# A change to a kernel

A Trainium2 kernel in Tile. Each change is traced through the code before it is run; then its result is given, and at the end why.

## The inputs

From the reference program:

~~~python
D_MODEL = 1024
BATCH = 1
SEQ = 1024
DEPTH = 1
DEC_BATCH = 1
DEC_SEQ = 1024
PAST_LEN = 128
HEAD_DIM = 64
N_HEADS = 8
N_KV = 2
GROUP = N_HEADS // N_KV
ATT_WIDTH = N_HEADS * HEAD_DIM
KV_WIDTH = N_KV * HEAD_DIM
GM_HEADS = 8
GM_HD = 64
GM_WIDTH = GM_HEADS * GM_HD
MIX_WIDTH = ATT_WIDTH + GM_WIDTH
IN_WIDTH = ATT_WIDTH + 2 * KV_WIDTH + 2 * GM_WIDTH
BLK = 128
WINDOW = 128
CHUNK = 128
N_BUCKETS = 32
MAX_DIST = 128
D_FF = int(math.ceil(8 * D_MODEL / 3 / 256) * 256)
EPS = 1e-6
NEG = -1e30
kernel_name = "hymba_style_window_gqa_gmlp_encoder"
_drawn_inputs = setup_inputs
def setup_inputs(seed: int = 0) -> dict:
    key = jax.random.key(seed)
    ks = jax.random.split(key, 20)
    f = jnp.float32
    nrm = lambda k, shape, s: jax.random.normal(k, shape, f) * s
    L = DEPTH
    return {
        "x_prompt": nrm(ks[0], (BATCH, SEQ, D_MODEL), 1.0),
        "x_sample": nrm(ks[1], (DEC_BATCH, DEC_SEQ, D_MODEL), 1.0),
        "rel_bias_table": nrm(ks[2], (N_BUCKETS, N_HEADS), 0.5),
        "norm1": 1.0 + nrm(ks[3], (L, D_MODEL), 0.05),
        "w_in": nrm(ks[4], (L, D_MODEL, IN_WIDTH), D_MODEL ** -0.5),
        "q_gain": 1.0 + nrm(ks[5], (L, HEAD_DIM), 0.05),
        "k_gain": 1.0 + nrm(ks[6], (L, HEAD_DIM), 0.05),
        "sink": nrm(ks[7], (L, N_HEADS), 0.5),
        "v_gain": 1.0 + nrm(ks[8], (L, GM_WIDTH), 0.05),
        "w_s": nrm(ks[9], (L, GM_HEADS, CHUNK, CHUNK), CHUNK ** -0.5),
        "b_s": 1.0 + nrm(ks[10], (L, GM_HEADS, CHUNK), 0.1),
        "attn_out_gain": 1.0 + nrm(ks[11], (L, ATT_WIDTH), 0.05),
        "gmlp_out_gain": 1.0 + nrm(ks[12], (L, GM_WIDTH), 0.05),
        "w_o": nrm(ks[13], (L, MIX_WIDTH, D_MODEL), MIX_WIDTH ** -0.5),
        "norm2": 1.0 + nrm(ks[14], (L, D_MODEL), 0.05),
        "w_gate": nrm(ks[15], (L, D_MODEL, D_FF), D_MODEL ** -0.5),
        "w_up": nrm(ks[16], (L, D_MODEL, D_FF), D_MODEL ** -0.5),
        "w_down": nrm(ks[17], (L, D_FF, D_MODEL), D_FF ** -0.5),
    }
def setup_inputs(seed=0):
    import zlib
    import numpy as np
    out = dict(_drawn_inputs(seed))
    spreads = {}
    factors = {'sink': 64.0, 'v_gain': 3.129, 'b_s': 3.565}
    for name, (base, spread) in spreads.items():
        noise = np.random.default_rng([zlib.crc32(name.encode()), seed]).standard_normal(out[name].shape)
        drawn = base * np.exp(spread * noise) if base else spread * noise
        out[name] = __import__('jax').numpy.asarray(drawn.astype(out[name].dtype))
    for name, factor in factors.items():
        out[name] = (out[name] * factor).astype(out[name].dtype)
    return out
~~~

## The kernel

This version passes the check below. Parts that the changes do not touch are left out, as marked.

~~~python
import math
from contextlib import ExitStack
import concourse.bass as bass
import concourse.tile as tile
from concourse import mybir
from concourse.masks import make_identity
from concourse._compat import with_exitstack
F32 = mybir.dt.float32
F32R = mybir.dt.float32r
F16 = mybir.dt.float16
AF = mybir.ActivationFunctionType
ALU = mybir.AluOpType
AX = mybir.AxisListType
P = 128
D = 1024
KD = D // P
NT = 16
TS = 8
NH = 8
NKV = 2
HD = 64
AW = 512
GW = 512
NF = 22
EPS = 1e-6
NEG = -1e30
SINK_CLAMP = 80.0
SQRT_2_PI = math.sqrt(2.0 / math.pi)
GROUP = 4
NFILL = 3
PT_L = (0, 3)
PG = 1
MIX_UP = 256.0
WO2_AT = (7, 10, 11, 13)
WO_LD = (5, 7, 10, 11)
WO_AT = (6, 8, 11, 12)
WO_NORM = 16384.0
H_NORM = 256.0
W_NORM = 16384.0
A_NORM = 16384.0
AT = dict(
    loadx=-43.881, xhi=-33.043, xlo=-30.276, rsum=-29.644, rpow=-29.313, proj=-23.505, pstep=0.544, evac=0.058, qksum=-15.892,
    scale=-12.631, turnq=-12.312, hi=-10.517, lo=-7.619, sc=0.192, tr=3.624, trd=4.116, pv=2.327, ex=2.811,
    norm=6.71, norm2=11.259, finish=17.507, finish_pow=17.97, finish2=40.676, gmf=-26.818, gmstep=2.858, ld_gv=-5.686, st1=1.728,
    ld_gu=21.124, sp_gv=-2.88, sp_gu=25.516, gvstep=0.02, gustep=0.288, st2=11.369,
)
DT = dict(
    mx0=-13.949, mx1=-11.679, xr0=-11.199, xr1=-7.545, ta=-5.743, tb=-3.638, tc=1.886, nu=8.268, nt=8.797, h0=10.459,
    p0=13, h1=14.83, p1=15.401, raw0=45.957, raw1=54.748, prep=52.704, preps=0.249, tl=57.369, tls=0.412, tk=58.051,
    tks=0.597, ul=64.811, uls=0.974, uk=67.481, uks=0.956,
)
TW = {
    ("A", 0): 0.425, ("A", 1): -0.02, ("A", 2): -0.026, ("A", 3): -0.012, ("A", 4): 0.017, ("A", 5): 0.003,
    ("A", 7): 0.01, ("A", 9): 0.05, ("A", 10): 0.101, ("A", 11): 0.139, ("A", 12): 0.255, ("A", 13): 0.366,
    ("A", 14): -0.112, ("A", 15): 0.09, ("Q", 0): -0.49, ("Q", 1): -0.405, ("Q", 2): -0.405, ("Q", 3): -0.393,
    ("Q", 4): -0.149, ("Q", 5): -0.094, ("Q", 6): -0.269, ("Q", 7): 0.195, ("Q", 8): -0.509, ("Q", 9): 0.131,
    ("Q", 10): 0.105, ("Q", 11): -0.02, ("Q", 13): 0.167, ("Q", 14): -0.094, ("Q", 15): -0.031, ("R", 0): 0.027,
    ("R", 1): 0.004, ("R", 2): 0.004, ("R", 3): 0.004, ("R", 5): 0.186, ("R", 6): 0.009, ("R", 9): 0.094,
    ("R", 10): 0.135, ("R", 11): 0.361, ("R", 12): 0.138, ("R", 13): 0.167, ("R", 14): 0.185, ("R", 15): 0.316,
}
@with_exitstack
def kernel_body(
    ctx: ExitStack,
    tc: tile.TileContext,
    xn: bass.AP,
    xT: bass.AP,
    w_in: bass.AP,
    w_o: bass.AP,
    wg: bass.AP,
    wu: bass.AP,
    wd: bass.AP,
    wsT: bass.AP,
    consts: bass.AP,
    vg: bass.AP,
    tab: bass.AP,
    onehot: bass.AP,
    out: bass.AP,
):
    nc = tc.nc
    cp = ctx.enter_context(tc.tile_pool(name="cp", bufs=1))
    sm = ctx.enter_context(tc.tile_pool(name="sm", bufs=4))
    big = ctx.enter_context(tc.tile_pool(name="big", bufs=4))
    k4p = ctx.enter_context(tc.tile_pool(name="k4p", bufs=1))
    psm = ctx.enter_context(tc.tile_pool(name="psm", bufs=4, space=bass.MemoryType.PSUM))
    psx = ctx.enter_context(tc.tile_pool(name="psx", bufs=4, space=bass.MemoryType.PSUM))
    dr = ctx.enter_context(tc.tile_pool(name="dr", bufs=1, space=bass.MemoryType.DRAM))
    slots = {"L": 12, "M": 8, "XL": 3, "XN": 3, "S": 9}
    def k4(tag, name, shape=(P, D), dt=F32):
        return k4p.tile(list(shape), dt, tag=tag, name=name, bufs=slots[tag])
    def h16(name, shape=(P, KD, 512), dt=F32R):
        return big.tile(list(shape), dt, tag="h16", name=name)
    def backwards(ap):
        parts, (step, n) = ap.ap
        return bass.AP(tensor=ap.tensor, offset=ap.offset + (n - 1) * step, ap=[list(parts), [-step, n]])
    def small(name, w, bufs=2, dt=F32):
        return sm.tile([P, w], dt, tag=f"s_{name}", name=name, bufs=bufs)
    def mm(name, shape):
        return psm.tile(list(shape), F32, tag="mm", name=name)
    def xx(name, shape):
        return psx.tile(list(shape), F32, tag="xx", name=name)
    def split(hi, lo, src):
        nc.scalar.copy(hi, src)
        nc.vector.tensor_sub(lo, src, hi.bitcast(F32))
    def split16(hi, lo, src):
        nc.scalar.copy(hi, src)
        nc.vector.tensor_sub(lo, src, hi)
    def split_gain(hi, lo, src, gain):
        nc.scalar.mul(hi, src, gain)
        nc.vector.scalar_tensor_tensor(lo, src, gain, hi.bitcast(F32), ALU.mult, ALU.subtract)
    def split_gain16(hi, lo, src, gain):
        nc.scalar.mul(hi, src, gain)
        nc.vector.scalar_tensor_tensor(lo, src, gain, hi, ALU.mult, ALU.subtract)
    load = nc.sync.dma_start
    store = nc.sync.dma_start
    ident = cp.tile([P, P], F32, name="ident")
    make_identity(nc, ident)
    nhalf = cp.tile([P, 16], F32, name="nhalf")
    nc.gpsimd.memset(nhalf, -0.5)
    pm = cp.tile([P, 2], F32, name="pm")
    nc.gpsimd.memset(pm[:, 0:1], -0.5)
    nc.gpsimd.memset(pm[:, 1:2], 0.5)
    onec = cp.tile([P, P], F32, name="onec")
    nc.gpsimd.memset(onec, 1.0)
    cst = cp.tile([P, 3 * KD + 2 * NH + 2], F32, name="cst")
    nc.sync.dma_start(cst, consts)
    g1s, gos, n2g = (cst[:, n * KD : (n + 1) * KD] for n in range(3))
    sks, bss = (cst[:, 3 * KD + n * NH : 3 * KD + (n + 1) * NH] for n in range(2))
    qgs, kgs = (cst[:, 3 * KD + 2 * NH + n : 3 * KD + 2 * NH + n + 1] for n in range(2))
    n2s = cp.tile([P, KD], F32, name="n2s")
    qg8 = cp.tile([P, 1], F32, name="qg8")
    nc.vector.tensor_scalar_mul(qg8, qgs, -1.0 / math.sqrt(HD))
    skc = cp.tile([P, NH], F32, name="skc")
    nc.vector.tensor_scalar(skc, sks, -1.0, SINK_CLAMP, ALU.mult, ALU.add)
    def rsqrt_mean(name, ms, w, eps, up=1.0):
        t = small(name + "_e", w)
        if up == 1.0:
            nc.vector.tensor_scalar_add(t, ms, eps)
        else:
            nc.vector.tensor_scalar(t, ms, eps, up**-2, ALU.add, ALU.mult)
        r = small(name + "_r", w)
        nc.gpsimd.tensor_tensor(r, t, nhalf[:, :w], ALU.pow)
        return r
    mix_a = [dr.tile([P, AW], F32, name=f"mix_a{t}") for t in range(NT)]
    mix_g = [dr.tile([P, GW], F32, name=f"mix_g{t}") for t in range(NT)]
    x1_d = [dr.tile([P, D], F32, name=f"x1_d{t}") for t in range(NT)]
    t_d = [[dr.tile([P, 4, 512], F32, name=f"t_d{s}_{i}") for i in range(7)] for s in range(2)]
    act_d = [dr.tile([P, NF // 2, 2, 512], F32, name=f"act_d{i}") for i in range(7)]
    row_d = dr.tile([NH, 512], F32, name="row_d")
    rstd_all = cp.tile([P, NT], F32, name="rstd_all")
    rstd1 = [rstd_all[:, t : t + 1] for t in range(NT)]
    w_in_v = w_in.rearrange("(k p) c -> p k c", p=P)
    wq_hi = h16("wq_hi")
    wq_lo = h16("wq_lo")
    wkv = h16("wkv", (P, 2, KD, 256))
    hT = {}
    xst = {}
    def load_x(t):
        st = k4("XL", f"xs{t}", (P, KD, P))
        load(st, xT[t])
        xst[t] = st
    def split_x_hi(t):
        hi = k4("S", f"xh{t}", (P, KD, P), F32R)
        nc.scalar.copy(hi, xst[t])
        xst[t] = (xst[t], hi)
    def split_x_lo(t, eng=nc.vector):
        st, hi = xst.pop(t)
        lo = k4("S", f"xl{t}", (P, KD, P), F32R)
        eng.tensor_sub(lo, st, hi.bitcast(F32))
        hT[t] = lambda k: (hi[:, k, :], lo[:, k, :])
    def split_x(t):
        load_x(t)
        split_x_hi(t)
        split_x_lo(t)
    xms = {}
    xns = {}
    def rstd1_load(t, tag="XN"):
        xns[t] = k4(tag, f"xn{t}")
        load(xns[t], xn[t])
    def rstd1_sum(t):
        if t not in xns:
            rstd1_load(t)
        xt = xns.pop(t)
        xms[t] = small("x_ms", 1)
        nc.scalar.activation(xt, xt, AF.Square, scale=1.0 / 32.0, accum_out=xms[t])
    def rstd1_pow(t):
        e = small("x_e", 1)
        nc.vector.tensor_scalar_add(e, xms.pop(t), EPS)
        nc.gpsimd.tensor_tensor(rstd1[t], e, nhalf[:, :1], ALU.pow)
    def mm3(ps, x, w_hi, w_lo, first, last):
        xh, xl = x
        nc.tensor.matmul(ps, xh, w_hi, start=first, stop=False)
        nc.tensor.matmul(ps, xh, w_lo, start=False, stop=False)
        nc.tensor.matmul(ps, xl, w_hi, start=False, stop=last)
    def load_wq(k):
        st = k4("XN", f"wq{k}", (P, AW))
        load(st, w_in_v[:, k, 0:AW])
        split_gain(wq_hi[:, k, :], wq_lo[:, k, :], st, g1s[:, k : k + 1])
    def load_wkv(k0):
        st = k4("XN", f"wkv{k0}", (P, 4, 256))
        load(st, w_in_v[:, k0 : k0 + 4, AW : AW + 256])
        for j in range(4):
            k = k0 + j
            split_gain(wkv[:, 0, k, :], wkv[:, 1, k, :], st[:, j, :], g1s[:, k : k + 1])
    tabs = cp.tile([NKV * 16 + 1, NH], F32, name="tabs")
    oh = k4("S", "oh", (33, 512))
    pq0 = [mm(f"pq{t}", [P, AW]) for t in range(GROUP)]
    his, los = [], []
    for k in range(KD):
# ... lines 209 to 214 left out
        j = k % 2
        load(st[:, j], xT[0:GROUP, :, k, :].rearrange("t p j -> p t j"))
        split(hi[:, j], lo[:, j], st[:, j])
        load_wq(k)
        for t in range(GROUP):
            mm3(pq0[t], (hi[:, j, t, :], lo[:, j, t, :]), wq_hi[:, k, :], wq_lo[:, k, :], k == 0, k == KD - 1)
        if k == 0:
            nc.gpsimd.memset(tabs, NEG)
            load(tabs[0:32, :], tab)
            load(oh, onehot)
        if k == 2:
            ps_row = xx("ps_row", [NH, 512])
            nc.tensor.matmul(ps_row, tabs, oh, start=True, stop=True)
            rows = k4("S", "rows", (NH, 512))
            nc.vector.tensor_scalar_mul(rows, ps_row, -1.0)
            nc.gpsimd.dma_start(row_d, rows)
    for t in range(GROUP):
        hT[t] = lambda k, t=t: (his[k // 2][:, k % 2, t, :], los[k // 2][:, k % 2, t, :])
    for k0 in (0, 4):
        load_wkv(k0)
    for t in range(GROUP):
        rstd1_load(t, "L")
    bias = h16("bias", (P, NH, 384), F32)
    load(bias, bass.AP(tensor=row_d.tensor, offset=row_d.offset + 1, ap=[[1, P], [512, NH], [1, 384]]))
    junk = k4("S", "junk", (P, KD, P))
    vss = cp.tile([P, 2], F32, name="vss")
    nc.gpsimd.memset(vss, 0.0)
    nc.scalar.activation(junk, wkv[:, 0, :, P:256].bitcast(F32), AF.Square, accum_out=vss[:, 0:1])
    ps_v = xx("ps_v", [P, 2])
    nc.tensor.matmul(ps_v, onec, vss, start=True, stop=True)
    vtot = cp.tile([P, 1], F32, name="vtot")
    nc.vector.tensor_scalar_add(vtot, ps_v[:, 0:1], 1e-37)
    sv = cp.tile([P, 1], F32, name="sv")
    epsv = cp.tile([P, 1], F32, name="epsv")
    nc.gpsimd.tensor_tensor(sv, vtot, nhalf[:, :1], ALU.pow)
    nc.vector.tensor_scalar_mul(sv, sv, 512.0)
    nc.vector.tensor_scalar_min(epsv, sv, 1e18)
    nc.vector.tensor_mul(epsv, epsv, epsv)
    nc.vector.tensor_scalar_mul(epsv, epsv, EPS * MIX_UP**-2)
    kT = {}
    vS = {}
    def seq_tiles(s):
        kT[s] = [k4("L", f"k{c}{s}", (P, TS * P), F32R) for c in "hl"]
        vS[s] = k4("L", f"v{s}", (P, TS, 2, P), F16)
    qT = {}
    live = {}
    def proj_pieces(t):
        if t < GROUP:
            pq = pq0[t]
        else:
            pq = mm(f"pq{t}", [P, AW])
            for k in range(KD):
                mm3(pq, hT[t](k), wq_hi[:, k, :], wq_lo[:, k, :], k == 0, k == KD - 1)
                yield
        r1 = rstd1[t]
        qk = k4("S", f"qk{t}")
        nc.scalar.mul(
            qk[:, 0:AW].rearrange("p (j v d) -> p v j d", v=NKV, d=HD),
            pq.rearrange("p (v j d) -> p v j d", v=NKV, d=HD),
            r1,
        )
        pkv = (xx if t < GROUP else mm)(f"pkv{t}", [P, 256])
        live[t] = [qk, pkv]
        rs = small("rs", 1)
        nc.vector.tensor_mul(rs, r1, sv)
        live[t].append(rs)
        for k in range(KD):
            mm3(pkv, hT[t](k), wkv[:, 0, k, :], wkv[:, 1, k, :], k == 0, k == KD - 1)
            if k % 2:
                yield
    def proj_evac(t):
        s, i = divmod(t, TS)
        qk, pkv, rs = live[t]
        nc.scalar.mul(
            qk[:, AW : AW + P], pkv[:, 0:P], rstd1[t]
        )
        nc.scalar.mul(vS[s][:, i, 0, :], pkv[:, P:256], rs)
        sq = k4("XN", f"sq{t}")
        live[t].append(sq)
        nc.scalar.activation(sq[:, 0:640], qk[:, 0:640], AF.Square)
    def qk_sum(t):
        s, i = divmod(t, TS)
        qk, pkv, rs, sq = live[t]
        nc.vector.scalar_tensor_tensor(
            vS[s][:, i, 1, :], pkv[:, P:256], rs, vS[s][:, i, 0, :], ALU.mult, ALU.subtract
        )
        ss = small("qk_ss", 10)
        nc.vector.tensor_reduce(ss, sq[:, 0:640].rearrange("p (h d) -> p h d", d=HD), AX.X, ALU.add)
        live[t] = (qk, rsqrt_mean("qk", ss, 10, EPS * HD, 8.0))
    def qk_scale(t):
        qk, rqk = live[t]
        qd = qk[:, 0:640].rearrange("p (h d) -> p h d", d=HD)
        nc.vector.tensor_tensor(qd, qd, rqk[:, :, None].to_broadcast([P, 10, HD]), ALU.mult)
    def qk_turn(t):
        qk = live[t][0]
        pk = mm(f"pk{t}", [P, P])
        nc.tensor.transpose(pk, qk[:, AW:640], ident)
        pt = mm(f"pt{t}", [P, NH // 2, P])
        for j in range(NH // 2):
            nc.tensor.transpose(pt[:, j, :], qk[:, j * P : (j + 1) * P], ident)
        live[t] = (pk, pt)
    def qk_hi(t):
        s, i = divmod(t, TS)
        pk, pt = live[t]
        nc.scalar.mul(kT[s][0][:, i * P : (i + 1) * P], pk, kgs)
        qT[t] = k4("S", f"qt{t}", (P, 2, NH // 2, P), F32R)
        nc.scalar.mul(qT[t][:, 0], pt, qg8)
    def qk_lo(t):
        s, i = divmod(t, TS)
        pk, pt = live.pop(t)
        ks = slice(i * P, (i + 1) * P)
        nc.vector.scalar_tensor_tensor(
            kT[s][1][:, ks], pk, kgs, kT[s][0][:, ks].bitcast(F32), ALU.mult, ALU.subtract
        )
        nc.vector.scalar_tensor_tensor(
            qT[t][:, 1], pt, qg8, qT[t][:, 0].bitcast(F32), ALU.mult, ALU.subtract
        )
    class Attn:
        def __init__(self, t):
            self.t = t
            self.s, self.i = divmod(t, TS)
            self.lo_b, hi_b = max(self.i - 1, 0), min(self.i + 1, TS - 1)
            self.nb = hi_b - self.lo_b + 1
            self.W = self.nb * P
            self.off = (self.lo_b - self.i + 1) * P
            self.mn = small("mx", NH)
            self.sums = small("sums", NH)
            self.prs, self.pTs, self.phs = {}, {}, {}
        def scores(self, hp):
            t, W = self.t, self.W
            sc = self.prs[hp] = k4("M", f"sc{t}_{hp}", (P, 2, 384))
            keys = slice(self.lo_b * P, self.lo_b * P + W)
            ps = [xx(f"ps{t}_{hp}_{v}", [P, 384]) for v in range(NKV)]
            for n, (a, b) in enumerate(((0, 0), (0, 1), (1, 0))):
                for v in range(NKV):
                    rows = slice(v * HD, (v + 1) * HD)
                    nc.tensor.matmul(
                        ps[v][:, :W], qT[t][rows, a, hp, :], kT[self.s][b][rows, keys], start=n == 0, stop=n == 2
                    )
            for v in range(NKV):
                h = v * GROUP + hp
                nc.vector.tensor_tensor_reduce(
                    out=sc[:, v, :W],
                    in0=ps[v][:, :W],
                    in1=backwards(bias[:, h, 383 - self.off - W + 1 : 384 - self.off]),
                    scale=1.0,
                    scalar=-NEG,
                    op0=ALU.add,
                    op1=ALU.min,
                    accum_out=self.mn[:, h : h + 1],
                )
        def exps(self, hp):
            W = self.W
            sc = self.prs[hp]
            for v in range(NKV):
                h = v * GROUP + hp
                nc.scalar.activation(
                    sc[:, v, :W],
                    sc[:, v, :W],
                    AF.Exp,
                    bias=self.mn[:, h : h + 1],
                    scale=-1.0,
                    accum_out=self.sums[:, h : h + 1],
                )
        def norm(self):
            self.e = e = small("ab", NH)
            nc.vector.tensor_tensor(e, self.mn, skc, ALU.min)
            nc.vector.tensor_add(e, e, sks)
            nc.scalar.activation(e, e, AF.Exp)
        def norm2(self):
            self.f = small("f", NH)
            nc.vector.tensor_add(self.e, self.sums, self.e)
            nc.vector.reciprocal(self.f, self.e)
        def turn(self, hp):
            W = self.W
            sc = self.prs.pop(hp)
            ph = k4("M", f"ph{self.t}_{hp}", (P, 2, 2, W), F16)
            nc.scalar.copy(ph[:, 0], sc[:, :, :W])
            nc.vector.tensor_sub(ph[:, 1], sc[:, :, :W], ph[:, 0])
            self.phs[hp] = ph
        def turn_dma(self, hp):
            ph, W = self.phs.pop(hp), self.W
            pT = k4("L" if hp in PT_L else "M", f"pT{self.t}_{hp}", (P, 2, 2, W), F16)
            dst = pT.rearrange("p c j (b q) -> p (c j b) q", q=P)
            load(dst, ph.rearrange("p c j w -> p (c j w)"), transpose=True)
            for v in range(NKV):
                self.pTs[v * GROUP + hp] = pT[:, :, v]
        def pv(self, h):
            if h == 0:
                self.po = mm(f"po{self.t}", [P, NH, HD])
            pT = self.pTs.pop(h)
            v = h // 4
            for b in range(self.nb):
                vh = vS[self.s][:, self.lo_b + b, 0, v * HD : (v + 1) * HD]
                vl = vS[self.s][:, self.lo_b + b, 1, v * HD : (v + 1) * HD]
                bs = slice(b * P, (b + 1) * P)
                nc.tensor.matmul(self.po[:, h, :], pT[:, 0, bs], vh, start=b == 0, stop=False)
                nc.tensor.matmul(self.po[:, h, :], pT[:, 0, bs], vl, start=False, stop=False)
                nc.tensor.matmul(self.po[:, h, :], pT[:, 1, bs], vh, start=False, stop=b == self.nb - 1)
        def finish(self):
            self.o = o = k4("L", f"o{self.t}", (P, 2, AW))
            nc.vector.tensor_tensor(
                o[:, 0].rearrange("p (h d) -> p h d", h=NH),
                self.po,
                self.f[:, :, None].to_broadcast([P, NH, HD]),
                ALU.mult,
            )
            self.ms = small("a_ms", 1)
            nc.scalar.activation(o[:, 1], o[:, 0], AF.Square, scale=1.0 / math.sqrt(AW), accum_out=self.ms)
        def finish_pow(self):
            t = small("a_e", 1)
            nc.vector.scalar_tensor_tensor(t, self.ms, MIX_UP**-2, epsv, ALU.mult, ALU.add)
            self.ra = small("a_r", 1)
            nc.gpsimd.tensor_tensor(self.ra, t, nhalf[:, :1], ALU.pow)
        def finish2(self):
            o = self.o
            nc.scalar.mul(o[:, 0], o[:, 0], self.ra)
            store(mix_a[self.t], o[:, 0])
    wgl = {}
    gst = {}
    def load_gw(nm_, j):
        c0 = {"gv": 1280, "gu": 768}[nm_]
        gst[nm_, j] = k4("XL", f"st{nm_}{j}", (P, 2, 512))
        load(gst[nm_, j], w_in_v[:, 2 * j : 2 * j + 2, c0 : c0 + 512])
    def split_gw(nm_, k):
        if k == 0:
            wgl[nm_] = (h16(f"w{nm_}_hi"), h16(f"w{nm_}_lo"))
        hi, lo = wgl[nm_]
        split_gain(hi[:, k, :], lo[:, k, :], gst[nm_, k // 2][:, k % 2, :], g1s[:, k : k + 1])
    pxg = {}
    def gm_pieces(t, z):
# ... lines 446 to 448 left out
        ps = mm(f"p{nm_}{t}", [P, GW])
        for k in range(KD):
            mm3(ps, hT[t](k), wgl[nm_][0][:, k, :], wgl[nm_][1][:, k, :], k == 0, k == KD - 1)
            yield
        if z:
            c = t % GROUP
            dst = grp[t // GROUP][0][c // 2][:, c % 2, :] if c else pxg[t][:, 1]
            nc.scalar.activation(dst, ps, AF.Gelu_apprx_tanh, scale=rstd1[t])
        elif t < NFILL:
            nc.scalar.mul(pxg[t][:, 0], ps, rstd1[t])
        else:
            nc.scalar.activation(pxg[t][:, 0], ps, AF.Gelu_apprx_tanh, scale=rstd1[t])
        yield
    def run(it, n=None):
        while n is None or n > 0:
            if next(it, "end") == "end":
                return False
            if n is not None:
                n -= 1
        return True
    seq_tiles(0)
    for t in range(GROUP):
# ... lines 471 to 473 left out
    def at(time, fn, *args):
        events.append((time, len(events), fn, args))
    att = {}
    fills = {}
    def start_attn(t):
        att[t] = Attn(t)
    def fill(t, n):
        if t not in fills:
            fills[t] = proj_pieces(t) if t < NT else gm_pieces(t - NT, 0)
        run(fills[t], n)
    def xlo(t):
        split_x_lo(t % NT)
    for t in range(NT):
        T = 8.0 * t
        R, Q, A = (T + TW.get((c, t), 0.0) for c in "RQA")
# ... lines 489 to 530 left out
    for t in range(NT, NT + NFILL):
        T = 8.0 * t
# ... lines 533 to 538 left out
    E = mybir.EngineType
# ... lines 540 to 562 left out
        ms = small("v_ms", 1)
# ... lines 564 to 572 left out
    def gm_group(gi):
        run(gm_group_pieces(gi))
# ... lines 575 to 599 left out
    wss = cp.tile([P, KD], F32, name="wss")
    wgain = cp.tile([P, KD], F32, name="wgain")
    winv = cp.tile([P, 1], F32, name="winv")
    def wo_sum(k):
        st = k4("XN", f"wss{k}")
        load(st, w_o[k * P : (k + 1) * P, :])
        nc.scalar.activation(st, st, AF.Square, scale=gos[:, k : k + 1], accum_out=wss[:, k : k + 1])
    def wo_gain():
        ps = xx("ps_w", [P, KD])
        nc.tensor.matmul(ps, onec, wss, start=True, stop=True)
# ... lines 610 to 621 left out
    def wo_load(k):
        wraw[k] = [k4("XN", f"wr{j}", (P, 2, 512)) for j in (k, k + 4)]
        for r, j in zip(wraw[k], (k, k + 4)):
            load(r, w_o[j * P : (j + 1) * P, :].rearrange("p (z d) -> p z d", z=2))
    def wo_step(k):
        r0, r1 = wraw[k]
        for r, j in ((r0, k), (r1, k + 4)):
            tc.keep_in_program_order(nc.scalar.mul(r, r, wgain[:, j : j + 1]))
        b11, b12, b21, b22 = r0[:, 0], r0[:, 1], r1[:, 0], r1[:, 1]
        split16(wo[0][0][:, k, :], wo[0][1][:, k, :], b11)
        split16(wo[2][0][:, k, :], wo[2][1][:, k, :], b21)
        nc.vector.tensor_sub(b11, b12, b11)
        nc.vector.tensor_sub(b12, b22, b12)
        nc.vector.tensor_sub(b22, b22, b11)
        nc.vector.tensor_sub(b21, b21, b22)
    def wo_step2(k):
        r0, r1 = wraw.pop(k)
        b11, b12, b21, b22 = r0[:, 0], r0[:, 1], r1[:, 0], r1[:, 1]
        for i, src in ((1, b22), (3, b12), (4, b11), (5, b21)):
            split16(wo[i][0][:, k, :], wo[i][1][:, k, :], src)
    def wo_last():
        wo[6] = [k4("L", f"wo6{c}", (P, 4, 512), F16) for c in "hl"]
        for z in range(2):
            st = k4("XN", f"wq_{z}", (P, 2, 512))
            r0 = (4 + 2 * z) * P
            load(st, w_o[r0 : r0 + 2 * P, 512:D].rearrange("(k p) d -> p k d", p=P))
            for j in range(2):
                k = 2 * z + j
                split_gain16(wo[6][0][:, k, :], wo[6][1][:, k, :], st[:, j], wgain[:, 4 + k : 5 + k])
    h2 = {}
    st_b = {}
    EARLY = [(0, 0), (0, 1), (1, 0), (1, 1)]
    kss = cp.tile([P, 8], F32, name="kss")
    winvs, wsc = {}, {}
    def early_sum(i):
        p, m = EARLY[i // 2]
        st = k4("XL", f"es{i}")
        load(st, (wg, wu)[m][2 * p + i % 2].rearrange("p k c -> p (k c)"))
        nc.scalar.activation(st, st, AF.Square, accum_out=kss[:, i : i + 1])
    def early_scale():
        ps = xx("ps_es", [P, 4, 2])
        nc.tensor.matmul(ps, onec, kss, start=True, stop=True)
        er = cp.tile([P, 2, 4], F32, name="es_er")
        e, r = er[:, 0], er[:, 1]
        nc.vector.tensor_reduce(e, ps, AX.X, ALU.add)
        nc.vector.tensor_scalar(e, e, W_NORM**-2, 1e-37, ALU.mult, ALU.add)
        nc.gpsimd.tensor_tensor(r, e, nhalf[:, 0:4], ALU.pow)
        nc.vector.tensor_mul(e, e, r)
        nc.vector.tensor_scalar_mul(e, e, n2r[:, 1:2])
        for j, key in enumerate(EARLY):
            wsc[key], winvs[key] = r[:, j : j + 1], e[:, j : j + 1]
    pairs = [(s * TS + q, s * TS + q + 4) for s in range(2) for q in range(4)]
    mixes, xrs, pms = {}, {}, {}
    def mix_load(t):
        mixes[t] = k4("XL", f"mix{t}")
        load(mixes[t][:, 0:AW], mix_a[t])
        load(mixes[t][:, AW:D], mix_g[t])
    def xr_load(t):
        xrs[t] = k4("XN", f"xr{t}")
        load(xrs[t], xn[t])
    def turn_a(n):
        pm_ = []
        for t in pairs[n]:
            mx_ = mixes.pop(t)
            for z in range(2):
                pt = xx(f"pm{t}_{z}", [P, 4, P])
                for j in range(4):
                    k = z * 4 + j
                    nc.tensor.transpose(pt[:, j, :], mx_[:, k * P : (k + 1) * P], ident)
                pm_.append(pt)
        sc = h16(f"sc{n}", (P, 8, 4, P), F32)
        tl = [k4("S", f"mo{n}_{i}", (P, 2, 2, 4, P), F16) for i in range(4)]
        ops = [(tl[i // 2][:, i % 2, 0], tl[i // 2][:, i % 2, 1]) for i in range(7)]
        st_b[n] = (sc, ops, [])
        pms[n] = pm_
        a11, a12, p21, a22 = pm_
        a21, s1 = sc[:, 0], sc[:, 1]
        split16(*ops[0], a11)
        split16(*ops[2], a12)
        nc.scalar.copy(a21, p21)
        nc.vector.tensor_add(s1, a22, a21)
        split16(*ops[5], a22)
        st_b[n][2].extend((0, 2, 5))
    def turn_b(n):
        sc, ops, done = st_b[n]
        a11, a12, p21, a22 = pms.pop(n)
        a21, s1, s2, s3, s4 = (sc[:, i] for i in range(5))
        nc.vector.tensor_sub(s3, a11, a21)
        nc.vector.tensor_sub(s2, s1, a11)
        split16(*ops[1], s2)
        nc.vector.tensor_sub(s4, a12, s2)
        split16(*ops[3], s3)
        done.extend((1, 3))
    def turn_c(n):
        sc, ops, done = st_b[n]
        assert 1 in done
        split16(*ops[4], sc[:, 1])
        split16(*ops[6], sc[:, 4])
        done.extend((4, 6))
    for t in range(NT):
        if t + 1 < NT and t + 1 >= NFILL:
            split_x(t + 1)
        if t >= NFILL:
# ... lines 725 to 728 left out
            if t % GROUP != 1 or t == 1:
                gm_chain(t)
        up = gm_pieces(t, 1)
        if t > GROUP and t % GROUP == 1:
            group = gm_group_pieces(t // GROUP - 1)
            while run(group, 1):
                run(up, 1)
            gm_chain(t - 1)
            gm_chain(t)
        if t == NT - 1:
            for q in pairs[0]:
                mix_load(q)
            turn_a(0)
            for q in pairs[0]:
                xr_load(q)
            turn_b(0)
            turn_c(0)
        run(up)
        if 1 <= t < 5:
            wo_sum(2 * t - 2)
            wo_sum(2 * t - 1)
        if t == 5:
            wo_gain()
        if 3 <= t < 11:
            early_sum(t - 3)
# ... lines 754 to 759 left out
    def norm_pair(name, total, mul, width=1):
        e = cp.tile([P, 2 * width], F32, name=name + "_e")
        r = cp.tile([P, 2 * width], F32, name=name + "_r")
        for j in range(2):
            nc.vector.tensor_scalar(e[:, j : j + 1], total, mul, 1e-37, ALU.mult, ALU.add)
        nc.gpsimd.tensor_tensor(r, e, pm, ALU.pow)
        return r
    n2ss = small("m", 1)
    n2j = small("sums", KD)
    nc.scalar.activation(n2j, n2g, AF.Square, accum_out=n2ss)
    ps_n2 = xx("ps_n2", [P, 1])
    nc.tensor.matmul(ps_n2, onec, n2ss, start=True, stop=True)
    n2r = norm_pair("n2", ps_n2, H_NORM**-2)
    nc.vector.tensor_scalar_mul(n2s, n2g, n2r[:, 0:1])
    early_scale()
    def o_product(ops, i, ps, first, last):
        for k in range(4):
            mh, ml = ops[i][0][:, k, :], ops[i][1][:, k, :]
            wh, wl = wo[i][0][:, k, :], wo[i][1][:, k, :]
            more = dict(skip_group_check=not first)
            nc.tensor.matmul(ps, mh, wh, start=first and k == 0, stop=False, **more)
            nc.tensor.matmul(ps, mh, wl, start=False, stop=False, **more)
            nc.tensor.matmul(ps, ml, wh, start=False, stop=last and k == 3, **more)
    def o_norm(t):
        xt = x1s.pop(t)
        store(x1_d[t], xt)
        xs = k4("L", f"xs{t}")
        ms = small("a_ms", 1)
        nc.scalar.activation(xs, xt, AF.Square, scale=1.0 / 32.0, accum_out=ms)
        r2 = rsqrt_mean("a", ms, 1, EPS)
        nc.scalar.mul(xs, xt, r2)
        st_b["x", t] = xs
    def o_pair(n):
        def product(i, ps, first, last):
            tick(7 * n + i)
            assert i in st_b[n][2]
            o_product(st_b[n][1], i, ps, first, last)
        sc = st_b[n][0]
        x_t, x_u = (xrs.pop(t) for t in pairs[n])
        flat = [sc[:, i].rearrange("p a b -> p (a b)") for i in range(8)]
        u2, p7, p5 = flat[5:8]
        def done(x, z, src):
            sl = slice(z * 512, (z + 1) * 512)
            nc.vector.scalar_tensor_tensor(x[:, sl], src, winv, x[:, sl], ALU.mult, ALU.add)
# ... lines 804 to 831 left out
    def o_h2(t):
        xs = st_b.pop(("x", t))
        hf = k4("L", f"hf{t}", (P, KD, P))
        for z in range(2):
            pt = xx(f"ph{t}_{z}", [P, 4, P])
            for j in range(4):
                k = z * 4 + j
                nc.tensor.transpose(pt[:, j, :], xs[:, k * P : (k + 1) * P], ident)
            for j in range(4):
                k = z * 4 + j
                nc.scalar.mul(hf[:, k, :], pt[:, j, :], n2s[:, k : k + 1])
        h2s[t] = hf
# ... lines 844 to 849 left out
        def put(op, src):
            if s == 0 and op < 4:
                if op % 2 == 0 and (s, op) not in tops:
                    top_pair(s, op)
                hi, lo = tops[s, op]
                split16(hi[:, :, cs], lo[:, :, cs], src)
            else:
                store(t_d[s][op][:, :, cs], src)
# ... lines 858 to 862 left out
        h0 = hfs.pop(t - 4)
        b11, b21, b12, b22 = h0[:, 0:4, :], h0[:, 4:8, :], hf[:, 0:4, :], hf[:, 4:8, :]
        put(B22, b22)
        ta = k4("L", f"ta{t}", (P, 2, 4, P))
        tb = k4("L", f"tb{t}", (P, 2, 4, P))
# ... lines 868 to 876 left out
    def top_load(s, i, z, tag="XL"):
        traw[s, i, z] = k4(tag, f"tr{s}_{i}_{z}", (P, 2, 512))
        assert s == 0 or len(puts) == NT
        load(traw[s, i, z], t_d[s][i][:, 2 * z : 2 * z + 2, :])
    def top_pair(s, i):
        pair = h16(f"top{s}_{i}", (P, 2, 2, 4, 512), F16)
        for j in range(2):
            tops[s, i + j] = (pair[:, j, 0], pair[:, j, 1])
# ... lines 885 to 900 left out
    NP = NF // 2
    visits = [(0, (0,))] + [(p, (0, 1)) for p in range(1, NP)] + [(0, (1,))]
    mats = [(v, m, s) for v, (p, ss) in enumerate(visits) for s in ss for m in range(2)]
    def load_raw(key, tag=None):
        v, m = key
        p = visits[v][0]
        w = (wg, wu)[m]
        raws[key] = []
        for c in range(2):
            r = k4(tag or ("XL", "XN")[m], f"raw{v}_{m}_{c}", (P, KD, P))
            load(r, w[2 * p + c])
            raws[key].append(r)
    junk_e = []
    def square_sum(src, acc):
        if not junk_e:
            junk_e.append(k4("XN", "junk_e"))
        nc.scalar.activation(junk_e[0], src, AF.Square, accum_out=acc)
    def key_sum(key):
        ss = small("mx", 2)
        for c in range(2):
            square_sum(raws[key][c].rearrange("p k c -> p (k c)"), ss[:, c : c + 1])
        wsc[key] = ss
# ... lines 923 to 925 left out
        ps = xx(f"pks{p}_{m}", [P, 2])
        nc.tensor.matmul(ps, onec, ss, start=True, stop=True)
# ... lines 928 to 964 left out
    def product(key, s, i, ps, first, last):
        op = wops[key, i]
        th, tl = tops[s, i]
        assert s == 0 and i < 4 or (s, i, 1) in convs
        for k in range(4):
            more = dict(skip_group_check=not first)
            nc.tensor.matmul(ps, op[:, 0, k, :], th[:, k, :], start=first and k == 0, stop=False, **more)
            nc.tensor.matmul(ps, op[:, 0, k, :], tl[:, k, :], start=False, stop=False, **more)
            nc.tensor.matmul(ps, op[:, 1, k, :], th[:, k, :], start=False, stop=last and k == 3, **more)
    gates = {}
    last = {}
    def last_step(i):
        for fn in last.get(i, ()):
            fn()
    asum = [cp.tile([P, 2 * NP], F32, name=f"asum{s}") for s in range(2)]
    wdss = cp.tile([P, NF], F32, name="wdss")
    def wd_sum(c):
        st = k4("XL", f"wds{c}")
        load(st, wd[c * P : (c + 1) * P, :])
        nc.scalar.activation(st, st, AF.Square, accum_out=wdss[:, c : c + 1])
    wd_next = iter(range(NF))
    def wd_step():
        c = next(wd_next, None)
        if c is not None:
            wd_sum(c)
    def soon(key, i):
        if i == 0:
            load_raw(key, "XN")
        for j in {2: (0, 1), 3: (2, 3), 4: (4,), 5: (5,), 6: (6,)}.get(i, ()):
            prep_op(key, j)
    def matrix(n):
# ... lines 996 to 1053 left out
        def gate(dst, src):
            nc.scalar.activation(dst, src, AF.Silu, scale=iv)
        def up(g, src):
            nc.vector.scalar_tensor_tensor(g, src, iv, g, ALU.mult, ALU.mult)
        def mul(i, ps, first, last):
            if n < 6:
                tick(56 + 7 * n + i)
            product(key, s, i, ps, first, last)
        out_ = gate if m == 0 else up
        pa = bank(f"pa{nm}", [P, 512])
        mul(0, pa, True, True)
        nc.scalar.copy(u2, pa)
        prep(0)
        pb = bank(f"pb{nm}", [P, 512])
        mul(1, pb, True, True)
        prep(1)
        nc.vector.tensor_add(u2, pb, u2)
        mul(2, pa, False, True)
        out_(g0[:, 0], pa)
        prep(2)
        pc = bank(f"pc{nm}", [P, 512])
        mul(3, pc, True, True)
        nc.scalar.copy(p7, pc)
        prep(3)
        pd = bank(f"pd{nm}", [P, 512])
        mul(4, pd, True, True)
        nc.scalar.copy(p5, pd)
        prep(4)
        nc.vector.tensor_add(p7, p7, u2)
        mul(5, pc, False, True)
        c21, c12, c22 = (g1[:, 0], g0[:, 1], g1[:, 1]) if m == 0 else (ua[:, 1], u2, p7)
        nc.vector.tensor_add(c21, pc, u2)
        out_(g1[:, 0], c21)
        prep(5)
        mul(6, pd, False, True)
        nc.vector.tensor_add(c22, p7, p5)
        out_(g1[:, 1], c22)
# ... lines 1091 to 1093 left out
        if m == 1:
# ... lines 1095 to 1105 left out
            for i, a in enumerate(acts):
                store(act_d[i][:, p, s, :], a)
    side = []
    def do(time, fn, *args):
        side.append((time, len(side), fn, args))
    def tick(time):
        while side and side[0][0] <= time:
            _, _, fn, args = side.pop(0)
            fn(*args)
    for n, pair in enumerate(pairs):
        T = 7 * n
        for j, t in enumerate(pair):
            if n:
                do(T + DT[f"mx{j}"], mix_load, t)
                do(T + DT[f"xr{j}"], xr_load, t)
            do(T + DT["nt" if j == 0 else "nu"], o_norm, t)
            do(T + DT[f"h{j}"], o_h2, t)
            do(T + DT[f"p{j}"], o_put, t)
        if n:
            do(T + DT["ta"], turn_a, n)
            do(T + DT["tb"], turn_b, n)
            do(T + DT["tc"], turn_c, n)
    do(DT["raw0"], load_raw, (0, 0), "S")
    do(DT["raw1"], load_raw, (0, 1))
    for i in range(7):
        do(DT["prep"] + i * DT["preps"], prep_op, (0, 0), i)
    for k in range(6):
        do(DT["tl"] + k * DT["tls"], top_load, 0, 4 + k // 2, k % 2)
        do(DT["tk"] + k * DT["tks"], top_conv, 0, 4 + k // 2, k % 2)
    for k in range(14):
        do(DT["ul"] + k * DT["uls"], top_load, 1, k // 2, k % 2)
        do(DT["uk"] + k * DT["uks"], top_conv, 1, k // 2, k % 2)
    side.sort(key=lambda e: e[:2])
    for n in range(len(pairs)):
        o_pair(n)
    tick(56)
    def all_sum(name, cols, mul):
        w = cols.shape[1]
        ps = xx(f"ps{name}", [P, w])
        nc.tensor.matmul(ps, onec, cols, start=True, stop=True)
        tot = cp.tile([P, 1], F32, name=name + "_t")
        nc.vector.tensor_reduce(tot, ps, AX.X, ALU.add)
        return norm_pair(name, tot, mul)
    wds = []
    blocks = [p for p, ss in visits if 1 in ss]
    def load_wd(p):
        if p < 4:
# ... lines 1153 to 1155 left out
            blk = wds[p][:, p % 2]
            parts = [blk[:, 0], blk[:, 1]]
        else:
            parts = [k4("L" if p < 10 else "M", f"wd{p}_{j}", (P, 2, 512)) for j in range(2)]
        for j in range(2):
            c = 2 * blocks[p] + j
            load(parts[j], wd[c * P : (c + 1) * P, :].rearrange("p (z d) -> p z d", z=2))
        wblk[p] = parts
    wblk = {}
    asc, dinv = {}, {}
    wdr = []
    def act_scale(s):
        asc[s] = all_sum(f"asr{s}", asum[s], A_NORM**-2)
        dinv[s] = cp.tile([P, 1], F32, name=f"dinv{s}")
        nc.vector.tensor_mul(dinv[s], asc[s][:, 1:2], wdr[0][:, 1:2])
    def down_prep(i, p, late=None):
        st = k4("XN" if late is not None and p % 2 else "XL", f"as{i}_{p}", (P, 2, 512))
        load(st, act_d[i][:, blocks[p]])
        if i == 0:
            load_wd(p)
        x1, x2 = wblk[p][0][:, 0], wblk[p][0][:, 1]
        x3, x4 = wblk[p][1][:, 0], wblk[p][1][:, 1]
        a = k4("S", f"a{i}_{p}", (P, 2, 2, 512), F16)
        w = {0: x1, 2: x3, 3: x2, 5: x3, 4: x1, 6: x4}.get(i)
        if i == 1:
# ... lines 1181 to 1189 left out
        def split_act(s):
            split_gain16(a[:, 0, s], a[:, 1, s], st[:, s], asc[s][:, 0:1])
# ... lines 1192 to 1211 left out
    LEAD = 5
# ... lines 1213 to 1221 left out
    def rows_of(b, i):
        h, z = corner[i]
        s, q = divmod(b, 4)
        return s * TS + h * 4 + q, slice(z * 512, (z + 1) * 512)
    def y_load(i):
        if i in (2, 6):
            yb = h16(f"yb{i}", (P, 8, 512), F32)
            ys = [yb[:, b] for b in range(8)]
        else:
            pairs = [k4("XN" if c < 3 else "S", f"y{i}_{c}", (P, 2, 512)) for c in range(4)]
            ys = [pairs[b // 2][:, b % 2] for b in range(8)]
        for b in range(8):
            t, sl = rows_of(b, i)
            load(ys[b], x1_d[t][:, sl])
        return ys
    ub = h16("ub", (P, 8, 512), F32)
    vb = None
# ... lines 1239 to 1243 left out
    for fn in late:
        fn()
    banks += [xx(f"pd0_{b}", [P, 512]) for b in range(4, 8)]
    for n in range(LEAD):
        down_mm(banks, [ready[n]], n == 0, False, False, (1,))
    ready = down_prep(*steps[LEAD])
    ys = None
    for n, (i, p) in enumerate(steps):
# ... lines 1252 to 1257 left out
        if p == 0 and not more:
            banks = [(mm, xx)[b // 4](f"pd{i}_{b}", [P, 512]) for b in range(8)]
        if n == len(steps) - 2:
            held = ops
# ... lines 1262 to 1266 left out
        if i in (4, 5, 6) and p == 6:
            for b in range(8):
                src = (vb if i == 4 else ub)[:, b]
                nc.vector.scalar_tensor_tensor(ys[b], src, dinv[b // 4], ys[b], ALU.mult, ALU.add)
        if p < NP - 1:
            continue
        if i == 3:
            vb = h16("vb", (P, 8, 512), F32)
        for b in range(8):
            u, ps = ub[:, b], banks[b]
            if i == 0:
                nc.scalar.copy(u, ps)
            elif i == 1:
                nc.vector.tensor_add(u, ps, u)
            elif i == 3:
                nc.vector.tensor_add(vb[:, b], ps, u)
            else:
                t, sl = rows_of(b, i)
                nc.vector.scalar_tensor_tensor(ys[b], ps, dinv[b // 4], ys[b], ALU.mult, ALU.add)
                store(out[t][:, sl], ys[b])
_OUT_SHAPE = (NT, P, D)
def _bucket_onehot():
    import numpy as np
    rel = 256 - np.arange(512)
    half, exact, md = 16, 8, 128
    ret = (rel > 0).astype(np.int32) * half
    n = np.abs(rel)
    large = exact + (
        np.log(np.maximum(n, 1).astype(np.float32) / exact) / np.log(md / exact) * (half - exact)
    ).astype(np.int32)
    large = np.minimum(large, half - 1)
    b = ret + np.where(n < exact, n, large)
    oh = np.zeros((33, 512), np.float32)
    band = n <= 128
    oh[b[band], np.nonzero(band)[0]] = 1.0
    oh[32, ~band] = 1.0
    return oh
def _layout(inputs):
    import numpy as np
    a = {k: np.asarray(v) for k, v in inputs.items()}
    x = np.concatenate([a["x_prompt"], a["x_sample"]], axis=1).reshape(NT, P, D)
    xT = x.reshape(NT, P, KD, P).transpose(0, 3, 2, 1)
    def cols(w):
        return w[0].reshape(KD, P, NF, P).transpose(2, 1, 0, 3)
    def per_part(v):
        return v.reshape(-1, P).T
    both = [np.concatenate([a[k]] * 2, axis=1).reshape(P, 1) for k in ("q_gain", "k_gain")]
    sink = np.broadcast_to(a["sink"].reshape(1, NH), (P, NH))
    gains = np.concatenate([a["attn_out_gain"], a["gmlp_out_gain"]], axis=1)
    consts = [per_part(a["norm1"]), per_part(gains), per_part(a["norm2"]), sink, a["b_s"][0].T, *both]
    consts = np.concatenate(consts, axis=1)
    arrays = [
        ("xn", x),
# ... lines 1320 to 1330 left out
    ]
    return [(n, np.ascontiguousarray(v)) for n, v in arrays]
def kernel(**inputs):
    import concourse.bacc as _bacc
# ... lines 1335 to 1339 left out
    for name, a in _layout(inputs):
        arrays[f"in_{name}_dram"] = a
        args.append(
            nc.dram_tensor(f"in_{name}_dram", a.shape, _mybir.dt.from_np(a.dtype), kind="ExternalInput").ap()
        )
    args.append(nc.dram_tensor("out_0_dram", _OUT_SHAPE, F32, kind="ExternalOutput").ap())
# ... lines 1346 to 1351 left out
~~~

## The check

Each version is built for the chip and then run in the instruction-level simulator with its race detector on. The run must end, and the outputs must be finite and agree with the reference within bounds. A version can fail by a data race, a semaphore race, a deadlock, NaN or inf, wrong values, a read of memory that it has not written, or a refusal by the build. The simulator fills memory that was never written with NaN and refuses most reads of bytes that still belong to an earlier tile. Tile gives a tile its slot at its first write; tiles of one tag take their slots in the order in which the code first writes them, while other ready work may be reordered; a deadlock over slots is found when the kernel is built. The race detector takes semaphore waits and drains, with what follows from them, as order. Queue order serves between TensorE's matmuls and transposes, except in the row-tile case below; on another engine it does not order a compute instruction's write after an earlier compute instruction's read, whatever the distance. It also counts as data races, when nothing orders them, two engines on one PSUM bank and 32-partition quadrant, reads included; two matmuls from different row tiles of one tiling mode into one bank and quadrant; and two Pool instructions in which different Q7 cores both read or both write the same 16 partitions, the cores being counted from each operand's start partition. A wait on an engine's compute instruction covers its earlier compute instructions. Most reads of SBUF or PSUM bytes last written under another tensor's name are refused, padding included.

## Change 1, to the kernel above

~~~diff
--- before.py
+++ after.py
@@ -89,9 +89,6 @@
         return k4p.tile(list(shape), dt, tag=tag, name=name, bufs=slots[tag])
     def h16(name, shape=(P, KD, 512), dt=F32R):
         return big.tile(list(shape), dt, tag="h16", name=name)
-    def backwards(ap):
-        parts, (step, n) = ap.ap
-        return bass.AP(tensor=ap.tensor, offset=ap.offset + (n - 1) * step, ap=[list(parts), [-step, n]])
     def small(name, w, bufs=2, dt=F32):
         return sm.tile([P, w], dt, tag=f"s_{name}", name=name, bufs=bufs)
     def mm(name, shape):
@@ -235,7 +232,7 @@
     for t in range(GROUP):
         rstd1_load(t, "L")
     bias = h16("bias", (P, NH, 384), F32)
-    load(bias, bass.AP(tensor=row_d.tensor, offset=row_d.offset + 1, ap=[[1, P], [512, NH], [1, 384]]))
+    load(bias, bass.AP(tensor=row_d.tensor, offset=row_d.offset + 127, ap=[[-1, P], [512, NH], [1, 384]]))
     junk = k4("S", "junk", (P, KD, P))
     vss = cp.tile([P, 2], F32, name="vss")
     nc.gpsimd.memset(vss, 0.0)
@@ -356,7 +353,7 @@
                 nc.vector.tensor_tensor_reduce(
                     out=sc[:, v, :W],
                     in0=ps[v][:, :W],
-                    in1=backwards(bias[:, h, 383 - self.off - W + 1 : 384 - self.off]),
+                    in1=bias[:, h, self.off : self.off + W],
                     scale=1.0,
                     scalar=-NEG,
                     op0=ALU.add,
@@ -1287,7 +1284,7 @@
 _OUT_SHAPE = (NT, P, D)
 def _bucket_onehot():
     import numpy as np
-    rel = 256 - np.arange(512)
+    rel = np.arange(512) - 255
     half, exact, md = 16, 8, 128
     ret = (rel > 0).astype(np.int32) * half
     n = np.abs(rel)
~~~

### Trace

1. The hunks in order.
 - Hunk 1 removes the helper `backwards`, which built an access pattern with a negative innermost step.
 - Hunk 2 changes the DRAM source of the `bias` load. The offset goes from +1 to +127 and the outer step from +1 to -1. The destination `bias` (tag h16, [128, 8, 384] F32) is unchanged.
 - Hunk 3 makes `in1` of the score `tensor_tensor_reduce` a forward slice `bias[:, h, self.off : self.off + W]`.
 - Hunk 4 changes the host table from `rel = 256 - np.arange(512)` to `np.arange(512) - 255`.

2. Old meaning of the value. `row_d[h, c]` holds minus the bias of rel = 256 - c. `bias[p, h, j]` read c = 1 + p + j, so rel = 255 - p - j. The reversed slice started at j = 383 - off, so element w had j = 383 - off - w and rel = off + w - 128 - p. The key position minus the query position is (lo_b - i)*128 + w - p. With off = (lo_b - i + 1)*128 that equals off - 128 + w - p, so the two agree.

3. New meaning. `bias[p, h, j]` reads c = 127 - p + j, and rel = c - 255 = j - p - 128. With j = off + w this gives off + w - 128 - p, the same expression.
 - First tile, i = 0: lo_b = 0, off = 128, W = 256, so j runs 128..383. At p = 0, w = 0, rel = 0, the diagonal.
 - Middle tile, i = 3: lo_b = 2, off = 0, W = 384, so j runs 0..383. At p = 5, w = 133, rel = 0: key 256 + 133 = 389 and query 384 + 5 = 389.
 - Last tile, i = 7: lo_b = 6, off = 0, W = 256, so j runs 0..255. At p = 127, w = 255, rel = 0.
 The sign is therefore kept, including the `rel > 0` half of the buckets.

4. Does the new DRAM pattern leave its row? The lowest index is 127 - 127 + 0 = 0 and the highest is 127 - 0 + 383 = 510. Adding 512*7 for the last head gives 4094, inside the 4096 elements of `row_d`. `nc.gpsimd.dma_start(row_d, rows)` writes all 8 x 512 elements, so every byte read has been written under that name.

5. Table contents. The new rel runs -255..256, the same set as before in reversed order. `band = n <= 128` and `oh[32, ~band] = 1.0` still fill every column. `tabs` row 32 keeps `NEG` from the memset, since the load covers rows 0:32. Masked positions still become +1e30 in `rows` and vanish after exp with scale -1. Shape (33, 512) is unchanged, and so is `ps_row`, at 2048 bytes, one bank.

6. Is the write of `row_d` ordered before the read on another queue? The Trainium skill says DMAs are ordered only by a completion semaphore. `row_d` is a Tile DRAM tile and the source still names `row_d.tensor`, so the dependency is tracked from the access. Could a negative step hide the overlap? The span is 0..510 in each row, all inside the written region. The passing kernel already used a negative step on `bias` in an engine read, which was tracked. That concerns an SBUF free dimension, so it supports the DRAM case only in part.

7. Is the DMA itself legal? The destination is SBUF with its partitions in dim 0, [128, 8, 384], which meets the skill's rule that partitions come from dim 0. The source's last dim is contiguous, 384 elements or 1536 bytes, one run per (partition, head): 1024 runs, 64 per engine at k = 16, far below 65,535. The slowest dim is 128 on both sides. Source rows overlap, and the skill permits a source to repeat elements. The skill does not say whether a negative outer step on a DRAM source is refused. Nothing printed rejects it, and descriptors carry plain addresses computed from the steps. This is the residual risk.

8. The score instruction. `in0` is PSUM and `in1` is SBUF, one PSUM input only, with both [128, W] and fp32 aligned. `off + W` is 384, 384 and 256 in the three cases, never beyond 384, so no neighbouring head's columns are reached. The output `sc[:, v, :W]` and the accumulator `self.mn` are untouched. Both SBUF and PSUM operands start at partition 0, so no quadrant mismatch arises.

9. The removed helper. The only printed use of `backwards` was the score line, now replaced. Omitted lines cannot be searched. No instruction, tag or wait was added or dropped, so slots and SBUF use stay as they were.

10. Weighing. Index, sign, bounds and written bytes all close. The riskiest new access is the `[[-1, P], [512, NH], [1, 384]]` source at offset +127. Its range is closed by 127 - p + j in 0..510, and its order by the tracked `row_d` tile. A builder refusal of the negative DRAM step remains possible but has no printed support. A pass is expected.

Verdict before the run: it passes the check (chance of passing: 77 in 100).

### Result

The version was refused by the build.

~~~text
ValueError: I-375: neuron-cc cannot compile the DMA traced at kernel.py:235. Its source access pattern on row_d_163 is [[-1, 128], [512, 8], [1, 384]] ([step, count] in elements, after Bass reshaped it to match the other side), starting at element 127. Dim 0 has a step of -1, and only a later dim may step backwards through DRAM. Issue one DMA for each step of dim 0, or copy in forward order and reorder afterwards (a matmul with a flipped identity reverses the partitions of finite values).
  line 1345, in kernel: r = _run(nc, [arrays], core_ids=[0])
~~~

## Trying a fix

The build refuses the `bias` load. Its source on `row_d`, set by hunk 2, is `[[-1, 128], [512, 8], [1, 384]]` from element 127: dim 0, the partitions, steps by -1, and only a later dim may step backwards. Step 7 left this open as a risk. Partition p still needs columns 127 - p + j. With one copy of the 4096 elements per partition, that address is 4096p + 512h + 127 - p + j, a forward step of 4095. A new DRAM tile holding those copies keeps the forward score slice and the new table; reversing the last dim instead would undo the table hunk.

~~~diff
--- before.py
+++ after.py
@@ -144,4 +144,5 @@
     act_d = [dr.tile([P, NF // 2, 2, 512], F32, name=f"act_d{i}") for i in range(7)]
     row_d = dr.tile([NH, 512], F32, name="row_d")
+    rep_d = dr.tile([P, NH * 512], F32, name="rep_d")
     rstd_all = cp.tile([P, NT], F32, name="rstd_all")
     rstd1 = [rstd_all[:, t : t + 1] for t in range(NT)]
@@ -233,5 +234,6 @@
         rstd1_load(t, "L")
     bias = h16("bias", (P, NH, 384), F32)
-    load(bias, bass.AP(tensor=row_d.tensor, offset=row_d.offset + 127, ap=[[-1, P], [512, NH], [1, 384]]))
+    load(rep_d, bass.AP(tensor=row_d.tensor, offset=row_d.offset, ap=[[0, P], [1, NH * 512]]))
+    load(bias, bass.AP(tensor=rep_d.tensor, offset=rep_d.offset + 127, ap=[[NH * 512 - 1, P], [512, NH], [1, 384]]))
     junk = k4("S", "junk", (P, KD, P))
     vss = cp.tile([P, 2], F32, name="vss")
~~~

Every DRAM step is now zero or positive. The last element read is 127*4095 + 127 + 3584 + 383 = 524159, inside the 524288 that the broadcast writes. The new tile takes 2 MiB of DRAM and no SBUF slot. Tile should order the row write, the broadcast and the `bias` load through `row_d` and `rep_d`. The remaining risks are a refusal of the zero-step source and a fault in the score change that the build error hid; both look small. Chance of passing: 87 in 100.

The patched version passed the check.

The run confirms that the build accepts the forward-stepping source and that the values agree; the patched version was not run on a chip. The patch cures the fault: no DMA that it touches steps backwards, and the change's score slice, table and helper removal stay. It gives up the single-DMA route from `row_d` to `bias`, adding 2 MiB of DRAM and a wait for the broadcast. No other printed DMA needs the same mend.

## Why change 1 failed

The rule comes from the message: the build refuses a DMA whose DRAM access pattern steps backwards in dim 0, whatever its range or values. Before the change, the `bias` source stepped forwards in dim 0, and the reversal sat in `backwards(...)`, on the free dim of an SBUF operand of a VectorE instruction, outside the refused form.

On a chip. The build refuses this version, so no program exists and nothing reaches a chip.

The trace in hindsight. Step 7 reached the exact place and named the risk, then discounted it: "Nothing printed rejects it, and descriptors carry plain addresses computed from the steps." That takes the absence of a printed rule as support, as if any in-range pattern compiled. Step 10 then weighed the access by its range and order, neither of which touches the refusal, and its expectation of a pass was false. The counts in steps 2 to 5 and 8 hold, and the patched version passes with the score slice and the table that they support.

To carry over. When a DMA's DRAM pattern has a backward step, check the sign of dim 0's step, in the pattern as reshaped to match the other side, separately from its bounds; a backward step in dim 0 is refused by the build even when every element is in range, while a later dim may step backwards.
